# A change to a kernel

A Trainium2 kernel in raw Bass. Each change is traced through the code before it is run; then its result is given, and at the end why.

## The inputs

From the reference program:

~~~python
D_MODEL = 1024
BATCH = 1
SEQ = 512
DEPTH = 1
N_META = 16
GRID_W = 64
NA_WIN_ROWS = 8
NA_WIN_COLS = 16
NA_HEADS = 8
NA_HEAD_DIM = 64
NA_WIDTH = NA_HEADS * NA_HEAD_DIM
GLA_HEADS = 4
GLA_DK = 64
GLA_DV = 128
GLA_KW = GLA_HEADS * GLA_DK
GLA_VW = GLA_HEADS * GLA_DV
GLA_GATE_RANK = 16
GLA_GATE_TAU = 16.0
GLA_CHUNK = 64
MIX_WIDTH = NA_WIDTH + GLA_VW
IN_COLS = 3 * NA_WIDTH + 2 * GLA_KW + 2 * GLA_VW + 2 * GLA_GATE_RANK
D_FF = 2816
CONV_W = 3
RMS_EPS = 1e-6
HEAD_DIM = 64
ATTN_Q_HEADS = D_MODEL // (2 * HEAD_DIM)
ATTN_KV_HEADS = ATTN_Q_HEADS // 4
ATTN_GROUP = ATTN_Q_HEADS // ATTN_KV_HEADS
ATTN_WIDTH = ATTN_Q_HEADS * HEAD_DIM
KV_WIDTH = ATTN_KV_HEADS * HEAD_DIM
WINDOW = 128
BLOCK = 128
ROPE_THETA = 500000.0
ROT_DIM = HEAD_DIM // 4
RWKV_HEADS = D_MODEL // (2 * HEAD_DIM)
RWKV_WIDTH = RWKV_HEADS * HEAD_DIM
DECAY_RANK = 64
ICLR_RANK = 64
GATE_RANK = 128
N_BRANCH = 2
D_FF_2 = 4 * D_MODEL
PLE_DIM = 256
NORM_EPS = 1e-6
GN_EPS = 64e-5
O_Q = 0
def setup_inputs(seed=0):
    out = dict(first_inputs(seed))
    for name, value in second_inputs(seed + 1).items():
        if name != "x":
            out[name + "_2"] = value
    return out
def setup_inputs(seed=0):
    import zlib
    import numpy as np
    out = dict(_drawn_inputs(seed))
    spreads = {}
    factors = {'ffn_conv_b': 3.225,
     'norm_mix_2': 3.439,
     'q_norm_2': 8.0,
     'k_norm_2': 8.0,
     'sink_2': 8.0,
     'w2_2': 6.412,
     'k_k_2': 38.4,
     'k_a_2': 4.629,
     'lnx_w_2': 43.816,
     'lnx_b_2': 64.0,
     'norm_ple_2': 200.0,
     'norm_ffn_2': 8.0,
     'p_2': 6.623,
     'w_ple_gate_2': 8.0,
     'w_ple_2': 6.61}
    for name, (base, spread) in spreads.items():
        noise = np.random.default_rng([zlib.crc32(name.encode()), seed]).standard_normal(out[name].shape)
        drawn = base * np.exp(spread * noise) if base else spread * noise
        out[name] = __import__('jax').numpy.asarray(drawn.astype(out[name].dtype))
    for name, factor in factors.items():
        out[name] = (out[name] * factor).astype(out[name].dtype)
    return out
~~~

## The kernel

This version passes the check below. Parts that the changes do not touch are left out, as marked.

~~~python
import numpy as np
import concourse.bass as bass
from concourse import mybir
from contextlib import ExitStack
F32 = mybir.dt.float32
F32R = mybir.dt.float32r
U8 = mybir.dt.uint8
ALU = mybir.AluOpType
ACT = mybir.ActivationFunctionType
X = mybir.AxisListType.X
P = 128
D = 1024
KT = D // P
META = 16
GRID = 512
L = META + GRID
HALF = L // 2
NEAR = GRID + 2
SLOT = 256
EPS = 1e-6
# ... lines 21 to 26 left out
CH = 64
GATE_RANK = 16
DFF = 2816
FT = DFF // P
D_FF2 = 4096
HD = 64
NB = GRID // P
# ... lines 34 to 41 left out
for _name, _n in (("mix_pre", 8), ("na_gain", 4), ("gla_gain", 1), ("mix_post", 8), ("ffn_pre", 8),
                  ("ffn_post", 8), ("conv_b", 44), ("conv_w0", 44), ("conv_w1", 44), ("conv_w2", 44),
                  ("mix2", 8), ("mu", 14), ("w0", 8), ("a0", 8), ("k_k", 4), ("k_a", 4), ("r_k", 8),
                  ("lnx_w", 4), ("lnx_b", 4), ("ffn2", 8), ("ple", 8)):
# ... lines 46 to 50 left out
for _name, _n in (("ident", P), ("ones", P), ("head_ones", P), ("le", P), ("gt", P), ("ge", P), ("lt", P),
# ... lines 52 to 63 left out
def shape_constants():
# ... lines 65 to 74 left out
    put("ones", 1.0)
# ... lines 76 to 82 left out
    for at, first, count in ((1, 0, 3), (0, 0, 2), (3, 2, 2)):
# ... lines 84 to 107 left out
        self.n0, self.c0, self.count, self.tiles, self.before = n0, c0, count, tiles, before
# ... lines 109 to 117 left out
class Ring:
    def __init__(self, ctx, nc, tag):
        def sem(name):
            return nc.alloc_semaphore(f"{tag}_{name}")
        def sb(name, dt):
            return ctx.enter_context(nc.sbuf_tensor(f"{tag}_{name}", [P, 2, KT * SLOT], dt))
        self.raw, self.hi, self.lo = sb("w_raw", F32), sb("w_hi", F32R), sb("w_lo", F32R)
# ... lines 125 to 127 left out
        self.tile_done = sem("tile_done")
        self.tile_free = sem("tile_free")
        self.phases = []
    def phase(self, count, tiles=2):
        before = self.phases[-1] if self.phases else None
# ... lines 133 to 137 left out
def each_slot(eng, ph, body):
    def peeled(j):
        body(j, (ph.n0 + j) // 2, (ph.n0 + j) % 2)
    head = 2 + ph.n0 % 2
    pairs = (ph.count - head - 1) // 2
    if pairs < 2:
        for j in range(ph.count):
            peeled(j)
        return
    for j in range(head):
        peeled(j)
    with eng.Fori(0, pairs) as i:
        for r in range(2):
            body(head + 2 * i + r, (ph.n0 + head) // 2 + i, r)
    for j in range(head + 2 * pairs, ph.count):
        peeled(j)
def load_phase(sp, R, ph, src, size=KT * SLOT):
# ... lines 155 to 158 left out
    each_slot(sp, ph, load)
def hi_slot(act, nc, R, q, r, free, size=KT * SLOT):
    act.wait_ge(R.loaded[r], 16 * q + 16)
    if free is not None:
        act.wait_ge(R.tile_done, free)
    nc.scalar.activation(R.hi[:, r, 0:size], R.raw[:, r, 0:size], ACT.Copy).then_inc(R.hi_done, 1)
# ... lines 165 to 168 left out
def lo_slot(dve, nc, R, q, r, size=KT * SLOT):
    dve.wait_ge(R.hi_done, 2 * q + r + 1)
    nc.vector.tensor_tensor(R.lo[:, r, 0:size], R.raw[:, r, 0:size], R.hi[:, r, 0:size].bitcast(F32),
                            ALU.subtract).then_inc(R.split, 1)
def lo_next(dve, nc, R, ph, j, q, r):
    if isinstance(j, int) and j == ph.count - 1 and not ph.more:
        return
    lo_slot(dve, nc, R, q + r, 1 - r)
def three_pass(nc, out, w_hi, w_lo, u_hi, u_lo, start, stop):
    nc.tensor.matmul(out, w_hi, u_hi, start=start, stop=False)
    nc.tensor.matmul(out, w_lo, u_hi, start=False, stop=False)
    return nc.tensor.matmul(out, w_hi, u_lo, start=False, stop=stop)
def slots_in(R):
    return R.phases[-1].n0 + R.phases[-1].count
def hi_ahead(act, nc, R, ph, j, q, r):
    if isinstance(j, int) and ph.n0 + j + 2 >= slots_in(R):
        return
    hi_slot(act, nc, R, q + 1, r, ph.done(j))
def lo_ahead(dve, nc, R, ph, j, q, r):
# ... lines 188 to 194 stand in the diff
        t = ph.tiles * j + m
        if past(j, (len(outs) + ph.tiles - 1) // ph.tiles) or (isinstance(t, int) and t >= len(outs)):
            pe.wait_ge(R.tile_free, ph.c0 + t - len(outs) + 1)
        elif m == 0 and isinstance(j, int) and j == 0 and ph.c0:
            pe.wait_ge(R.tile_free, ph.c0)
        for part, (out, tok) in enumerate(outs[place]):
            for k, row in enumerate(rows):
                if ready and part == 0 and isinstance(t, int) and t == 0:
                    pe.wait_ge(ready[0], ready[1] + k + 1)
                at = k * cols + m * P
# ... lines 205 to 210 stand in the diff
            act.wait_ge(loaded[k // 2], 16)
        if k >= 2:
            act.wait_ge(free, k - 1)
        nc.scalar.activation(sq[:, k % 2, 0:tokens], x[:, k, :], ACT.Square).then_inc(squared, 1)
def norm_sum(pe, nc, ones, sq, squared, summed, outs):
    for k in range(KT):
        pe.wait_ge(squared, k + 1)
        for out, tok in outs:
            last = nc.tensor.matmul(out, ones, sq[:, k % 2, tok], start=k == 0, stop=k == KT - 1)
        last.then_inc(summed, 1)
def add_squares(pool, nc, sq, total, squared, added, n=0, count=KT - 1):
    for k in range(count):
        pool.wait_ge(squared, KT * n + k + 1)
        if k:
            pool.wait_ge(added, KT * n + k)
            nc.gpsimd.tensor_tensor(total, total, sq[:, k % 2, :], ALU.add).then_inc(added, 1)
        else:
            nc.gpsimd.tensor_copy(total, sq[:, k % 2, :]).then_inc(added, 1)
def sum_tokens(pe, nc, C, out, sq, n, groups, start, stop):
    for j in range(groups):
        last = nc.tensor.matmul(out[0:n, j:j + 1], sq[:, n * j:n * j + n], C("ones")[:, 0:1], start=start and j == 0, stop=stop and j == groups - 1)
    return last
def spread_tokens(pe, nc, C, outs, diag, n, groups):
    for j in range(groups):
        out = outs[j * len(outs) // groups]
        c0 = n * (j % (groups // len(outs)))
        last = nc.tensor.matmul(out[:, c0:c0 + n], C("ones")[0:n, :], diag[0:n, j, :], start=True, stop=True)
    return last
def on_diagonal(dve, nc, C, diag, values, n, groups):
    return nc.vector.tensor_tensor(diag[0:n], C("ident")[0:n, 0:n].unsqueeze(1).broadcast_to([n, groups, n]),
                                   values.unsqueeze(2).broadcast_to([n, groups, n]), ALU.mult)
def ahead_hi(act, nc, R, n, free):
    if n < slots_in(R):
        hi_slot(act, nc, R, n // 2, n % 2, free)
# ... lines 245 to 247 left out
def mixer_block(nc, io, C, PV, h, block, R, phases, u_hi, u_lo, acc):
    with ExitStack() as ctx:
        def sem(name):
            return nc.alloc_semaphore(f"m_{name}")
        def sb(name, shape, dt=F32):
            return ctx.enter_context(nc.sbuf_tensor(f"m_{name}", shape, dt))
        def gain(name, k=0):
            at = PARAMS[name][0] + k
            return PV[:, at:at + 1]
# ... lines 257 to 262 left out
        tmp = sb("tmp", [P, 2, 512])
# ... lines 264 to 270 left out
        bank = ctx.enter_context(nc.psum_tensor("m_bank", [P, 8, 512], F32))
# ... lines 272 to 277 left out
        sq = flat[:, 0:2 * L].rearrange("p (a b) -> p a b", a=2)
        unit, rs = flat[:, 2 * L:3 * L], flat[:, 3 * L:4 * L]
# ... lines 280 to 285 left out
        diag = state_flat[:, 0:5 * P].rearrange("p (a b) -> p a b", a=5)
        s = at_flat[:, 0:2 * ROW].rearrange("p (a b) -> p a b", a=2)
        pt = tmp[:].rearrange("p a b -> p (a b)")[:, 0:6 * P].rearrange("p (a b) -> p a b", a=2)
# ... lines 289 to 296 left out
        sq_sum = vg[:, 4, 0:L]
# ... lines 298 to 300 left out
        rows = lambda half, n: slice(64 * half, 64 * half + min(n, CH))
# ... lines 302 to 307 left out
        cut = META + GRID // 2
# ... lines 309 to 312 left out
        squared, summed, std_done, rs_done = sem("squared"), sem("summed"), sem("std_done"), sem("rs_done")
        normed, u_hi_done, u_done, const_loaded = sem("normed"), sem("u_hi_done"), sem("u_done"), sem("const_loaded")
# ... lines 315 to 325 left out
        s_done, s_read, mx_done, p_done, r_done = (sem(x) for x in ("s_done", "s_read", "mx_done", "p_done", "r_done"))
# ... lines 327 to 332 left out
        p_squared, sq_added = sem("p_squared"), sem("sq_added")
# ... lines 334 to 339 left out
        points += [(("scan", 0), 70)] + [(("states", t), 10) for t in range(5)] + [(("norm", 0), 50)]
# ... lines 341 to 343 left out
        for name, count in points:
# ... lines 345 to 356 left out
        def sum_heads(dve, t):
            n = size[t]
            dve.wait_ge(osq, t + 1)
            nc.vector.tensor_reduce(ssq[0:n, t, :], tmp[0:n, t % 2, :].rearrange("p (a b) -> p a b", a=4), X, ALU.add).then_inc(osq_sum, 1)
# ... lines 361 to 406 left out
        def _(pool):
# ... lines 408 to 419 left out
            add_squares(pool, nc, psq, sq_sum, p_squared, sq_added)
        @block.tensor
        def _(pe):
# ... lines 423 to 427 left out
            for k in range(KT):
                pe.wait_ge(u_done, k + 1)
                for r, c0, n, b in first_tiles:
# ... lines 431 to 434 left out
                    if k == KT - 1:
                        last.then_inc(R.tile_done, 1)
            pe.wait_ge(R.split, fm_gla.n0 + 2)
            for m in range(2):
# ... lines 439 to 445 left out
                last.then_inc(R.tile_done, 1)
            def token_tile(out, r, t):
                n, tk = size[t], tok[t]
                for k in range(KT):
# ... lines 450 to 455 left out
                    if k == KT - 1:
                        last.then_inc(R.tile_done, 1)
# ... lines 458 to 477 left out
            def products():
                for g in range(TILES):
                    n, m = slot_at(g)
                    r = n % 2
                    if m == 0:
                        pe.wait_ge(R.split, n + 1)
                    if g < FM:
                        pe.wait_ge(R.tile_free, fm_na.c0 + g)
                        for k in range(KT):
                            w = slice(k * SLOT + m * P, k * SLOT + m * P + P)
                            for left, right in ((R.hi, u_hi), (R.lo, u_hi), (R.hi, u_lo)):
                                start, stop = k == 0 and left is R.hi and right is u_hi, k == KT - 1 and right is u_lo
                                nc.tensor.matmul(bank[:, 6, 0:cut], left[:, r, w], right[:, k, 0:cut], start=start, stop=stop)
                                yield
                                last = nc.tensor.matmul(bank[:, 7, 0:GRID // 2], left[:, r, w], right[:, k, cut:L], start=start, stop=stop)
                                if stop:
                                    last.then_inc(R.tile_done, 1)
                                yield
                    else:
                        pe.wait_ge(R.tile_free, fm_na.c0 + (g if g == FM else g - 1))
                        yield from token_tile(bank[0:size[m], 6 + g % 2, 0:SLOT], r, m)
# ... lines 499 to 592 left out
            def half_products():
                for g in range(KT):
# ... lines 595 to 603 left out
                    for k in range(4):
                        c0 = 1024 * (m // 2) + k * SLOT + (m % 2) * P
                        for left, right in ((R.hi, u_hi), (R.lo, u_hi), (R.hi, u_lo)):
                            start, stop = k == 0 and left is R.hi and right is u_hi, k == 3 and right is u_lo
                            for i in range(2):
                                last = nc.tensor.matmul(bank[:, 6 + i, 0:HALF], left[:, r, c0:c0 + P], right[:, 4 + k, halves[i]],
                                                        start=start, stop=stop)
                                if stop and i == 1:
                                    last.then_inc(R.tile_done, 1)
# ... lines 613 to 634 left out
            def turn(i):
                count = near(i // NA_H)[1]
                pe.wait_ge(p_done, i + 1)
# ... lines 638 to 647 left out
            def values(i):
# ... lines 649 to 655 left out
                cols = slice(P * (hh // 2), P * (hh // 2) + P)
# ... lines 657 to 711 left out
        def _(act):
# ... lines 713 to 719 left out
            nc.scalar.activation(unit.rearrange("p (a b) -> p a b", a=2), bank[:, 4:6, 0:HALF], ACT.Sqrt,
                                 scale=1.0 / D, bias=EPS).then_inc(std_done, 1)
# ... lines 722 to 772 left out
            for t in range(5):
# ... lines 774 to 780 left out
                nc.scalar.activation(e_end[0:n, :, :].rearrange("p a b -> p (a b)"), bank[0:n, 3, :], ACT.Exp,
                                     scale=1.0 / 16).then_inc(e_done, 1)
# ... lines 783 to 814 left out
            def read_o(i):
# ... lines 816 to 820 left out
                nc.scalar.activation(gbuf(t)[:, hh // 2, c0:c0 + 64], bank[:, b, P + c0:P + c0 + 64], ACT.Copy,
                                     scale=rden[:, i:i + 1]).then_inc(o_read, 1)
# ... lines 823 to 874 left out
            for t in range(5):
                act.wait_ge(ot_done, t + 1)
                for f in range(4):
                    nc.scalar.activation(mixed_of(u_hi, f, t), turned_of(t, f), ACT.Copy,
                                         scale=gain("na_gain", f)).then_inc(mix_hi, 1)
# ... lines 880 to 888 left out
        def _(dve):
# ... lines 890 to 941 left out
            for t in range(5):
# ... lines 943 to 947 left out
                for d in range(2):
# ... lines 949 to 954 left out
                    cols = slice(min(n, CH) - 1, n, CH) if d == 0 else slice(0, n, CH)
# ... lines 956 to 1096 left out
def ffn_block(nc, io, C, PV, h, rms, block, R, into, out, groups, u_hi, u_lo, acc, before):
    with ExitStack() as ctx:
        def sem(name):
            return nc.alloc_semaphore(f"f_{name}")
        def sb(name, shape, dt=F32):
            return ctx.enter_context(nc.sbuf_tensor(f"f_{name}", shape, dt))
# ... lines 1103 to 1105 left out
        y_hi, y_lo = sb("y_hi", [P, 9, GRID], F32R), sb("y_lo", [P, 9, GRID], F32R)
        h_sq = sb("h_sq", [P, 2, L])
        T, TG = L // 6, 6
        diag = sb("diag", [P, TG, T])
        stat = sb("stat", [P, 2, TG])
# ... lines 1111 to 1113 left out
        bank = ctx.enter_context(nc.psum_tensor("f_bank", [P, 8, 512], F32))
        sq = c[:, 0, :, 0:GRID]
        sum_x = acc[:, :, 0:GRID]
        sq_sum = a[:, 0, 0, 0:GRID]
        sq_added = sem("sq_added")
        part = NEAR // 2
        halves = [slice(L - NEAR - 1, L - part), slice(L - part - 1, L)]
        outs = [[(bank[:, 2 * t + i, 0:part + 1], halves[i]) for i in range(2)] for t in range(4)]
# ... lines 1122 to 1126 left out
        u_hi_done, u_done, h_squared, h_summed = (sem(x) for x in ("u_hi_done", "u_done", "h_squared", "h_summed"))
        tok_sum, tok_std, tok_rs, tok_diag, row_done, row_read, centre = (
            sem(x) for x in ("tok_sum", "tok_std", "tok_rs", "tok_diag", "row_done", "row_read", "centre"))
        edges, convd, gelu_done, y_made, y_hi_done, y_done, acc_done = (
            sem(x) for x in ("edges", "convd", "gelu_done", "y_made", "y_hi_done", "y_done", "acc_done"))
        psquared, scaled, added = (sem(x) for x in ("psquared", "scaled", "added"))
# ... lines 1133 to 1185 left out
        def _(act):
# ... lines 1187 to 1200 left out
            def hidden(ph, t0, j, q, r):
                t = t0 + j
                for m in range(2):
# ... lines 1204 to 1206 left out
                    nc.scalar.activation(c[:, r, m, :], a[:, r, m, 0:NEAR], ACT.Identity,
                                         scale=column("conv_w1", FT * m + t), bias=column("conv_b", FT * m + t)).then_inc(centre, 1)
# ... lines 1209 to 1297 left out
def attention_block(nc, io, C, PV, h, zr, attn_t, stage, gate_pre, rms, block, R, qkv, mixed, gates, u_hi, u_lo, acc, before):
    with ExitStack() as ctx:
        def sem(name):
            return nc.alloc_semaphore(f"a_{name}")
        def sb(name, shape, dt=F32):
            return ctx.enter_context(nc.sbuf_tensor(f"a_{name}", shape, dt))
        def gain(name, k=0):
            at = PARAMS[name][0] + k
            return PV[:, at:at + 1]
        x = h[:, :, META:L]
        u_hi, u_lo = u_hi[:, :, 0:GRID], u_lo[:, :, 0:GRID]
        tmp = acc[:, :, 0:GRID]
# ... lines 1310 to 1322 left out
        bank = ctx.enter_context(nc.psum_tensor("a_bank", [P, 8, 512], F32))
        row_rs = rms[:, META:L]
        flat = lambda a: a.rearrange("p a b -> p (a b)")
        diag = flat(s[:])[:, 0:GRID].rearrange("p (a b) -> p a b", a=NB)
# ... lines 1327 to 1332 left out
        scaled, added, u_hi_done, u_done, x_squared, x_summed = (
            sem(x_) for x_ in ("scaled", "added", "u_hi_done", "u_done", "x_squared", "x_summed"))
        tok_sum, tok_std, tok_rs, tok_diag, row_done, row_read = (
            sem(x_) for x_ in ("tok_sum", "tok_std", "tok_rs", "tok_diag", "row_done", "row_read"))
# ... lines 1337 to 1340 left out
        s_done, s_read, s_sink, mx_done, p_done, r_done, t_done, pt_copied, o_done, o_read, ta, ta_read = (
# ... lines 1342 to 1381 left out
        def _(pe):
# ... lines 1383 to 1416 left out
            def products():
                for g in range(TILES):
                    m, r = g % 2, side_of(g)
                    if m == 0:
                        pe.wait_ge(R.split, mixed.n0 + g // 2 + 1)
                    pe.wait_ge(R.tile_free, mixed.c0 + max(g - 1, 0))
                    for k in range(KT):
                        at = k * SLOT + m * P
                        w_hi, w_lo = R.hi[:, r, at:at + P], R.lo[:, r, at:at + P]
                        nc.tensor.matmul(tile_bank(g), w_hi, u_hi[:, k, :], start=k == 0, stop=False)
                        yield
                        nc.tensor.matmul(tile_bank(g), w_lo, u_hi[:, k, :], start=False, stop=False)
                        yield
                        last = nc.tensor.matmul(tile_bank(g), w_hi, u_lo[:, k, :], start=False, stop=k == KT - 1)
                        if k == KT - 1:
                            last.then_inc(R.tile_done, 1)
                        yield
# ... lines 1434 to 1503 left out
        def _(act):
# ... lines 1505 to 1514 left out
            def qkv_slot(j, q, r):
                if j == 0:
                    act.wait_ge(tok_rs, 2)
                for t in range(NB):
                    act.wait_ge(R.tile_done, qkv.c0 + NB * j + t + 1)
                    nc.scalar.activation(tok[:, t, SLOT * j:SLOT * j + SLOT], bank[:, 4 + t, 0:SLOT], ACT.Copy,
                                         scale=pre[:, t:t + 1]).then_inc(R.tile_free, 1)
# ... lines 1522 to 1553 left out
            def read_o(i):
# ... lines 1555 to 1558 left out
                nc.scalar.activation(tok[:, n, hh * HD:hh * HD + HD], bank[:, 2 + i % 2, at:at + HD], ACT.Copy,
                                     scale=rden[:, i:i + 1]).then_inc(o_read, 1)
# ... lines 1561 to 1692 left out
def rwkv_block(nc, io, C, PV, zr, rw_t):
    with ExitStack() as ctx:
        def sem(name):
            return nc.alloc_semaphore(f"r_{name}")
        def sb(name, shape, dt=F32):
            return ctx.enter_context(nc.sbuf_tensor(f"r_{name}", shape, dt))
# ... lines 1699 to 1710 left out
        sg, rate, cum, before = (sb(n, [P, GRID]) for n in ("sg", "rate", "cum", "before"))
# ... lines 1712 to 1726 left out
        stat = reset[:, 0:16 * NB].rearrange("p (a b c) -> p a b c", a=2, b=NB)
        bank = ctx.enter_context(nc.psum_tensor("r_bank", [P, 8, 512], F32))
# ... lines 1729 to 1733 left out
        side_done, side_read, summed, c_done, e_done, kd1, kd_done, tt_done, bonus_done = (
            sem(n) for n in ("side_done", "side_read", "summed", "c_done", "e_done", "kd1", "kd_done", "tt_done", "bonus_done"))
        a_done, a_read, x_init, z_done, z_read, p_done, x_done, pt_done, xt_done = (
# ... lines 1737 to 1778 left out
        def _(pe):
# ... lines 1780 to 1812 left out
            def attention(u):
# ... lines 1814 to 1817 left out
                def products(left, right, b, at, hh, half, out):
                    for t in range(NB):
                        for h, f, o in zip(hh, half, out):
                            tk = slice(P * t + CH * f, P * t + CH * f + CH)
                            last = nc.tensor.matmul(bank[o, b + h, at + t * CH:at + t * CH + CH], left[hp(h), d, tk],
                                                    right[hp(h), d, tk], start=True, stop=True)
                    return last
# ... lines 1825 to 1845 left out
            def level_products(u, k):
                if k == 1:
                    pe.wait_ge(a_read, 6 * u + 3)
                else:
                    pe.wait_ge(x_done, (NX - 1) * u + k - 1)
                block_products(lambda hh, half, t: bank[swap(hh, half), 4 + hh, t * CH:t * CH + CH],
                               lambda hh, half, t: ab_t[hp(half), hh, t, :], lambda hh, half, t: x[hp(half), hh, t, :]).then_inc(z_done, 1)
            def update(u, k):
# ... lines 1854 to 1858 left out
                if k < NX:
                    block_products(lambda hh, half, t: bank[hp(half), 2 + hh, t * CH:t * CH + CH],
                                   lambda hh, half, t: x_t[swap(hh, half), hh, t, :],
                                   lambda hh, half, t: z[swap(hh, half), hh, t, :]).then_inc(p_done, 1)
# ... lines 1863 to 1983 left out
        def _(act):
            def rates(u):
# ... lines 1986 to 1990 left out
                nc.scalar.activation(sg[:], bank[:, 6 + n % 2, :], ACT.Tanh, scale=0.5, bias=half_w0[:, 4 * d + fi:4 * d + fi + 1]).then_inc(side_read, 1)
                act.wait_ge(side_done, n + 2)
                nc.scalar.activation(rate[:], bank[:, 7 - n % 2, :], ACT.Tanh, scale=0.5, bias=half_a0[:, 4 * d + fi:4 * d + fi + 1]).then_inc(side_read, 1)
                act.wait_ge(side_read, n + 1)
                nc.scalar.activation(sg[:], sg[:], ACT.Identity, scale=0.5, bias=0.5).then_inc(sg_done, 1)
            def decays(u):
                act.wait_ge(c_done, u + 1)
                nc.scalar.activation(e_neg[:], cum[:], ACT.Exp, scale=KAPPA).then_inc(e_done, 1)
                nc.scalar.activation(e_pos[:], cum[:], ACT.Exp, scale=-KAPPA).then_inc(e_done, 1)
                nc.scalar.activation(before[:], before[:], ACT.Exp, scale=-KAPPA).then_inc(e_done, 1)
# ... lines 2001 to 2031 left out
            for fi in range(RW_FI):
                if fi >= 2:
                    act.wait_ge(ksum, fi - 1)
                nc.scalar.activation(bz[:, fi % 2, :], zr[:, K_ + fi, :], ACT.Square, scale=column("k_k", fi)).then_inc(sqk, 1)
            for fi in range(RW_FI):
                act.wait_ge(ksum, fi + 1)
                nc.scalar.activation(rw_t[:, fi, :], bank[:, fi, :], ACT.Sqrt).then_inc(kstd, 1)
# ... lines 2039 to 2041 left out
            nc.scalar.activation(zr[:, 13, :], zr[:, 13, :], ACT.Tanh, scale=0.5).then_inc(gate_tanh, 1)
            act.wait_ge(gate_tanh, 1)
            nc.scalar.activation(zr[:, 13, :], zr[:, 13, :], ACT.Identity, scale=0.5, bias=0.5).then_inc(gate_sig, 1)
# ... lines 2045 to 2068 left out
            for t in range(NB):
# ... lines 2070 to 2072 left out
                nc.scalar.activation(tiles(bz[:, t % 2, :]), zr[:, V_:V_ + RW_FI, t * P:t * P + P], ACT.Square).then_inc(ysq, 1)
            act.wait_ge(var, NB)
            nc.scalar.activation(stat[:, 1], stat[:, 1], ACT.Sqrt, scale=1.0 / HD, bias=GN_EPS).then_inc(gstd, 1)
            for fi in range(RW_FI):
# ... lines 2077 to 2079 left out
                nc.scalar.activation(bz[:, fi % 2, :], bank[:, 6 + fi % 2, :], ACT.Identity, scale=column("lnx_w", fi),
                                     bias=column("lnx_b", fi)).then_inc(scaled, 1)
        @block.vector
        def _(dve):
            def sums(u):
                fi, d = unit(u)
                dve.wait_ge(sg_done, u + 1)
                if u:
                    dve.wait_ge(e_done, 3 * u)
                nc.vector.tensor_tensor_scan(cum[:], reset[:], sg[:], 0.0, ALU.mult, ALU.add).then_inc(summed, 1)
            def decay_sums(u):
                fi, d = unit(u)
                dve.wait_ge(summed, 3 * fi + d + 1)
                if d == 0:
                    nc.vector.tensor_tensor(before[:], cum[:], sg[:], ALU.subtract).then_inc(c_done, 1)
                else:
                    total = chunked(cum[:])[:, :, CH - 1:CH].broadcast_to([P, NCH, CH])
                    nc.vector.tensor_tensor(chunked(before[:]), total, chunked(cum[:]), ALU.subtract).then_inc(summed, 1)
                    dve.wait_ge(summed, 3 * fi + 3)
# ... lines 2099 to 2122 left out
            def scale(u):
# ... lines 2124 to 2187 left out
            def inverse_lengths(fi):
                dve.wait_ge(kmax, fi + 1)
                nc.vector.reciprocal(rw_t[:, fi, :], rw_t[:, fi, :]).then_inc(krec, 1)
# ... lines 2191 to 2204 left out
            sums(0)
# ... lines 2206 to 2209 left out
            scale(0)
            scale_bonus(0)
            scale_reads(0)
            for u in range(NU):
                attention(u)
                more = u + 1 < NU
                for k in range(1, LEVELS):
                    if k < NX:
                        dve.wait_ge(p_done, (NX - 1) * u + k)
                        nc.vector.copy_predicated(changed_in(x, k, u % 2), level(u % 2, k), changed_out(2, k, u % 2)).then_inc(x_done, 1)
# ... lines 2220 to 2231 left out
                    if more and k == 1:
                        sums(u + 1)
# ... lines 2234 to 2238 left out
                    elif more and k == 4:
                        scale(u + 1)
# ... lines 2241 to 2257 left out
            per_head = lambda k, t: stat[:, k, t, :].rearrange("p (a b) -> p a b", a=4)
            over_head = lambda k, t: per_head(k, t).unsqueeze(3).broadcast_to([P, 4, 2, HD])
            dve.wait_ge(y0_read, NU)
            for t in range(NB):
# ... lines 2262 to 2268 left out
                nc.vector.tensor_scalar(stat[:, 0, t, :], stat[:, 0, t, :], 1.0 / HD, None, ALU.mult).then_inc(mean, 1)
                dve.wait_ge(mean, 2 * t + 2)
                nc.vector.tensor_tensor(y(t), y(t), over_head(0, t), ALU.subtract).then_inc(centred, 1)
# ... lines 2272 to 2274 left out
            nc.vector.reciprocal(stat[:, 1], stat[:, 1]).then_inc(grs, 1)
# ... lines 2276 to 2284 left out
def merge_block(nc, io, C, PV, h, attn_t, rw_t, gate_pre):
    with ExitStack() as ctx:
        def sem(name):
            return nc.alloc_semaphore(f"g_{name}")
        def sb(name, shape, dt=F32):
            return ctx.enter_context(nc.sbuf_tensor(f"g_{name}", shape, dt))
        def gain(name, k=0):
            at = PARAMS[name][0] + k
            return PV[:, at:at + 1]
        R = Ring(ctx, nc, "g")
        GROUPS = D_FF2 // D
        up = R.phase(4, 4)
        out = R.phase(4)
        ff1, ff2 = [], []
        for _ in range(GROUPS):
            ff1.append(R.phase(4))
            ff2.append(R.phase(4))
        ple = R.phase(1, 8)
        pgate = R.phase(4)
        x = h[:, :, META:L]
        u_hi, u_lo = sb("u_hi", [P, KT, GRID], F32R), sb("u_lo", [P, KT, GRID], F32R)
# ... lines 2306 to 2327 stand in the diff
        @block.sync
        def _(sp):
            def load_up(j, q, r):
                if j >= 2:
                    sp.wait_ge(R.split, j - 1)
                sp.dma_start(R.raw[:, r, :], io["w_up"][j, :, :]).then_inc(R.loaded[r], 16)
                if j == 1:
                    for k in range(4):
                        sp.dma_start(branch[:, 4 * k:4 * k + 4, :], gate_pre[:, 4 * k:4 * k + 4, :]).then_inc(gate_loaded[k], 16)
            each_slot(sp, up, load_up)
            sp.dma_start(p_raw[:], io["p"]).then_inc(p_loaded, 16)
            load_phase(sp, R, out, io["w_out"])
            for g in range(GROUPS):
                load_phase(sp, R, ff1[g], io["w_ff1"][4 * g:4 * g + 4])
                load_phase(sp, R, ff2[g], io["w_ff2"][4 * g:4 * g + 4])
            load_phase(sp, R, ple, io["w_ple"])
            load_phase(sp, R, pgate, io["w_ple_gate"])
            for t in range(KT):
                sp.wait_ge(x_done, t + 1)
                sp.dma_start(io["out"][:, t, :], x[:, t, :]).then_inc(stored, 16)
            sp.wait_ge(stored, 16 * KT)
        @block.gpsimd
# ... lines 2350 to 2383 stand in the diff
                    if j >= 1:
                        tile(2 * j - 2)
                        tile(2 * j - 1)
                each_slot(act, ph, slot)
# ... lines 2388 to 2399 stand in the diff
                nc.scalar.activation(y_hi[:, 4 * b:4 * b + 4, :], branches[b][:], ACT.Copy).then_inc(split_hi, 1)
            hi_slot(act, nc, R, 0, 0, None)
            def up_slot(j, q, r):
                hi_next(act, nc, R, up, j, q, r)
                act.wait_ge(gate_loaded[j], 16)
                for t in range(4 * j, 4 * j + 4):
                    nc.scalar.activation(branch[:, t, :], branch[:, t, :], ACT.Sigmoid).then_inc(gate_open, 1)
                if j >= 2:
                    for t in range(4 * (j - 2), 4 * (j - 2) + 4):
# ... lines 2409 to 2468 stand in the diff
                                        ALU.subtract).then_inc(split_lo, 1)
            lo_slot(dve, nc, R, 0, 0)
            def up_slot(j, q, r):
                lo_next(dve, nc, R, up, j, q, r)
                for m in range(4):
                    t = 4 * j + m
                    dve.wait_ge(R.tile_done, up.c0 + t + 1)
                    dve.wait_ge(gate_open, t + 1)
                    nc.vector.tensor_tensor(branch[:, t, :], bank[:, m, :], branch[:, t, :], ALU.mult).then_inc(R.tile_free, 1)
                if j >= 2:
                    for t in range(4 * (j - 2), 4 * (j - 2) + 4):
                        dve.wait_ge(R.tile_free, up.c0 + KT + t + 1)
                        nc.vector.tensor_tensor(branch[:, t, :], branch[:, t, :], branch[:, KT + t, :], ALU.add).then_inc(both, 1)
                    for t in range(4 * (j - 2), 4 * (j - 2) + 4):
# ... lines 2483 to 2507 stand in the diff
                    dve.wait_ge(R.tile_done, ple.c0 + t + 1)
# ... lines 2509 to 2519 stand in the diff
            each_slot(dve, pgate, pgate_slot)
class Consts:
    def __init__(self, t):
        self.all = t
    def __call__(self, name):
        at, n = CONSTS[name]
        return self.all[:, at:at + n]
def two_layers(nc, io):
    with ExitStack() as ctx:
        C = Consts(ctx.enter_context(nc.sbuf_tensor("consts", [P, N_CONSTS], F32)))
        PV = ctx.enter_context(nc.sbuf_tensor("params", [P, N_PARAMS], F32))
        h = ctx.enter_context(nc.sbuf_tensor("h", [P, KT, L], F32))
        rms = ctx.enter_context(nc.sbuf_tensor("rms", [P, L], F32))
        gate_pre = nc.dram_tensor("gate_pre", (P, 2 * KT, GRID), F32).ap()
        late = ExitStack()
        before = nc.snapshot_sems()
        with ExitStack() as shared:
# ... lines 2537 to 2544 left out
            u_hi, u_lo = (shared.enter_context(nc.sbuf_tensor(n, [P, KT, L], F32R)) for n in ("u_hi", "u_lo"))
            acc = shared.enter_context(nc.sbuf_tensor("acc", [P, KT, L], F32))
            block = shared.enter_context(nc.Block())
            after_mixer = mixer_block(nc, io, C, PV, h, block, R, mixer, u_hi, u_lo, acc)
            after_ffn = ffn_block(nc, io, C, PV, h, rms, block, R, into, out, groups, u_hi, u_lo, acc, after_mixer)
            attn_t, rw_t = (ctx.enter_context(nc.sbuf_tensor(n, [P, 4, GRID], F32, side="right")) for n in ("attn_t", "rw_t"))
            zr = late.enter_context(nc.sbuf_tensor("zr", [P, 14, GRID], F32, side="right"))
            attention_block(nc, io, C, PV, h, zr, attn_t, rw_t, gate_pre, rms, block, R, qkv, mixed, gates, u_hi, u_lo, acc, after_ffn)
# ... lines 2553 to 2560 left out
def _slots(w, rows=KT, cols=SLOT):
    r, n = w.shape
    assert r == rows * P and n % cols == 0
    return np.ascontiguousarray(w.reshape(rows, P, n // cols, cols).transpose(2, 1, 0, 3).reshape(n // cols, P, rows * cols))
def _columns(*vectors):
    return np.concatenate([np.asarray(v).reshape(-1, P).T for v in vectors], axis=1)
def pack(inputs):
# ... lines 2568 to 2572 left out
    z = np.pad(w[:, 3072:3104], ((0, 0), (0, SLOT - 32)))
# ... lines 2574 to 2576 left out
    pairs = np.concatenate([wf[:, :DFF].reshape(D, FT, 1, P), wf[:, DFF:].reshape(D, FT, 1, P)], axis=2)
    a["w_ffn_in"] = _slots(pairs.reshape(D, 2 * DFF))
    wo = i["w_ffn_out"][0]
    a["w_ffn_out"] = np.concatenate([_slots(np.pad(wo[g * D:(g + 1) * D], ((0, max(0, (g + 1) * D - DFF)), (0, 0)))) for g in range(3)])
# ... lines 2581 to 2595 left out
    q = w2[:, 0:512].reshape(D, 2, 4, HD).transpose(0, 2, 1, 3).reshape(D, 512)
# ... lines 2597 to 2605 left out
    a["w_ff2"] = np.concatenate([_slots(i["w_ff2_2"][0][g * D:(g + 1) * D]) for g in range(4)])
# ... lines 2607 to 2611 left out
def kernel(**inputs):
# ... lines 2613 to 2624 left out
    return np.ascontiguousarray(out.transpose(2, 1, 0).reshape(1, GRID, D))
~~~

## The check

Each version is built for the chip and then run in the instruction-level simulator with its race detector on. The run must end, and the outputs must be finite and agree with the reference within bounds. A version can fail by a data race, a semaphore race, a deadlock, NaN or inf, wrong values, a read of memory that it has not written, or a refusal by the build. The simulator fills memory that was never written with NaN and refuses most reads of bytes that still belong to an earlier tile.

## Change 1, to the kernel above

~~~diff
--- before.py
+++ after.py
@@ -188,7 +188,7 @@
     if isinstance(j, int) and ph.n0 + j + 2 >= slots_in(R):
         return
     lo_slot(dve, nc, R, q + 1, r)
-def gemm_slot(pe, nc, R, ph, j, q, r, u_hi, u_lo, outs, rows=range(KT), cols=SLOT, ready=None):
+def gemm_slot(pe, nc, R, ph, j, q, r, u_hi, u_lo, outs, rows=range(KT), cols=SLOT, ready=None, then=None):
     pe.wait_ge(R.split, 2 * q + r + 1)
     for m in range(ph.tiles):
         place = (r * ph.tiles + m) % len(outs)
@@ -205,6 +205,8 @@
                 last = three_pass(nc, out, R.hi[:, r, at:at + P], R.lo[:, r, at:at + P],
                                   u_hi[:, row, tok], u_lo[:, row, tok], k == 0, k == len(rows) - 1)
         last.then_inc(R.tile_done, 1)
+        if then:
+            then(m)
 def norm_square(act, nc, x, sq, free, squared, tokens, loaded):
     for k in range(KT):
         if k % 2 == 0:
@@ -2306,22 +2308,24 @@
         y_hi, y_lo = sb("y_hi", [P, KT, GRID], F32R), sb("y_lo", [P, KT, GRID], F32R)
         branch = sb("branch", [P, 2 * KT, GRID])
         p_raw = sb("p_raw", [P, 2, GRID])
-        sq, std, rs = branch[:, 8:10, :], branch[:, 10, :], branch[:, 11, :]
-        sq_sum_t = sb("sq_sum", [P, GRID])
-        sq_sum = sq_sum_t[:]
-        tmp = branch[:, 12:16, :]
+        p_hi, p_lo = sb("p_hi", [P, 2, GRID], F32R), sb("p_lo", [P, 2, GRID], F32R)
+        sq = branch[:, 8:10, :]
+        rows = sb("rows", [P, 3, GRID])
+        sq_sum, rs, diag = rows[:, 0, :], rows[:, 1, :], rows[:, 2, :].rearrange("p (a b) -> p a b", a=NB)
+        stat_t = sb("stat", [P, NB])
+        stat = stat_t[:]
         bank = ctx.enter_context(nc.psum_tensor("g_bank", [P, 8, 512], F32))
         whole = slice(0, GRID)
         outs = [[(bank[:, b, :], whole)] for b in range(4)]
         NORMS = {1: "ffn2", 2: "ple"}
         sq_added = sem("sq_added")
-        squared, summed, std_done, rs_done, normed, u_hi_done, u_done = (
-            sem(n) for n in ("squared", "summed", "std_done", "rs_done", "normed", "u_hi_done", "u_done"))
+        squared, tok_sum, tok_std, tok_rs, tok_diag, row_done, row_read, u_hi_done, u_done = (
+            sem(n) for n in ("squared", "tok_sum", "tok_std", "tok_rs", "tok_diag", "row_done", "row_read", "u_hi_done", "u_done"))
         split_hi, split_lo, gate_open, both, m_hi, m_done = (
             sem(n) for n in ("split_hi", "split_lo", "gate_open", "both", "m_hi", "m_done"))
         gate_loaded = [sem(f"gate_loaded{k}") for k in range(4)]
-        relu_hi, relu_sq, relu_done, p_loaded, p_hi, p_done, ple_read, ple_gated, x_done, stored = (
-            sem(n) for n in ("relu_hi", "relu_sq", "relu_done", "p_loaded", "p_hi", "p_done", "ple_read", "ple_gated", "x_done", "stored"))
+        relu_hi, relu_sq, relu_done, p_loaded, p_hi_done, p_done, gated, ple_gated, x_done, stored = (
+            sem(n) for n in ("relu_hi", "relu_sq", "relu_done", "p_loaded", "p_hi_done", "p_done", "gated", "ple_gated", "x_done", "stored"))
         branches = (attn_t, rw_t)
         flat = lambda a, t: a[:, bass.ds(t, 1), :].rearrange("p o n -> p (o n)")
         block = ctx.enter_context(nc.Block())
@@ -2350,34 +2354,48 @@
         def _(pool):
             for n in range(2):
                 if n:
-                    pool.wait_ge(summed, n)
-                add_squares(pool, nc, sq, sq_sum, squared, sq_added, n, KT)
+                    pool.wait_ge(tok_sum, n)
+                add_squares(pool, nc, sq, sq_sum, squared, sq_added, n)
         @block.tensor
         def _(pe):
-            def norm(n):
-                pe.wait_ge(sq_added, KT * n)
-                nc.tensor.matmul(bank[:, 4, :], C("ones"), sq_sum, start=True, stop=True).then_inc(summed, 1)
-            def products(ph, hi, lo, rows=range(KT), cols=SLOT, ready=None):
-                each_slot(pe, ph, lambda j, q, r: gemm_slot(pe, nc, R, ph, j, q, r, hi, lo, outs, rows, cols, ready))
+            def sums(n):
+                pe.wait_ge(sq_added, (KT - 1) * n)
+                sum_tokens(pe, nc, C, bank[:, 4, :], sq_sum, P, NB, True, False)
+                pe.wait_ge(squared, KT * n)
+                sum_tokens(pe, nc, C, bank[:, 4, :], sq[:, (KT - 1) % 2, :], P, NB, False, True).then_inc(tok_sum, 1)
+            def spread(n):
+                pe.wait_ge(tok_diag, n)
+                spread_tokens(pe, nc, C, [bank[:, 5, :]], diag, P, NB).then_inc(row_done, 1)
+            def products(ph, hi, lo, rows=range(KT), cols=SLOT, ready=None, then=None):
+                each_slot(pe, ph, lambda j, q, r: gemm_slot(pe, nc, R, ph, j, q, r, hi, lo, outs, rows, cols, ready,
+                                                            then and (lambda m: then(j, m))))
+            def after_first(j, m):
+                if j == 0:
+                    (sums, spread)[m](1)
+            def after_ple(j, m):
+                if m == 3:
+                    sums(2)
+            def after_gate(j, m):
+                if j == 0 and m == 0:
+                    spread(2)
             pe.wait_ge(split_lo, 2)
             each_slot(pe, up, lambda j, q, r: gemm_slot(pe, nc, R, up, j, q, r, y_hi, y_lo, outs,
                                                        range(4 * (j // 2), 4 * (j // 2) + 4), 512))
             products(out, u_hi, u_lo, ready=(m_done, 0))
-            norm(1)
             for g in range(GROUPS):
-                products(ff1[g], u_hi, u_lo, ready=(u_done, 0) if g == 0 else None)
-                products(ff2[g], y_hi, y_lo, ready=(relu_done, KT * g))
+                products(ff1[g], y_hi, y_lo, ready=(u_done, 0) if g == 0 else None, then=after_first if g == 0 else None)
+                products(ff2[g], u_hi, u_lo, ready=(relu_done, KT * g))
             pe.wait_ge(p_done, 1)
-            products(ple, y_hi, y_lo, range(2), D)
-            norm(2)
-            products(pgate, u_hi, u_lo, ready=(u_done, KT))
+            products(ple, p_hi, p_lo, range(2), D, then=after_ple)
+            products(pgate, y_hi, y_lo, ready=(u_done, KT), then=after_gate)
         @block.scalar
         def _(act):
             def squares(n, ph):
                 def tile(t):
                     act.wait_ge(R.tile_free, ph.c0 + t + 1)
+                    nc.scalar.activation(y_hi[:, t, :], x[:, t, :], ACT.Copy, scale=gain(NORMS[n], t)).then_inc(u_hi_done, 1)
                     if t >= 2:
-                        act.wait_ge(sq_added, KT * (n - 1) + t - 1)
+                        act.wait_ge(sq_added, (KT - 1) * (n - 1) + t - 1)
                     nc.scalar.activation(sq[:, t % 2, :], x[:, t, :], ACT.Square).then_inc(squared, 1)
                 def slot(j, q, r):
                     hi_next(act, nc, R, ph, j, q, r)
@@ -2388,12 +2406,10 @@
                 tile(KT - 2)
                 tile(KT - 1)
             def norm(n):
-                act.wait_ge(summed, n)
-                nc.scalar.activation(std, bank[:, 4, :], ACT.Sqrt, scale=1.0 / D, bias=EPS).then_inc(std_done, 1)
-            def norm_hi(n):
-                for k in range(KT):
-                    act.wait_ge(normed, KT * (n - 1) + k + 1)
-                    nc.scalar.activation(u_hi[:, k, :], tmp[:, k % 4, :], ACT.Copy).then_inc(u_hi_done, 1)
+                act.wait_ge(tok_sum, n)
+                nc.scalar.activation(stat, bank[:, 4, 0:NB], ACT.Sqrt, scale=1.0 / D, bias=EPS).then_inc(tok_std, 1)
+                act.wait_ge(row_done, n)
+                nc.scalar.activation(rs, bank[:, 5, :], ACT.Copy).then_inc(row_read, 1)
             def weights(ph):
                 each_slot(act, ph, lambda j, q, r: hi_next(act, nc, R, ph, j, q, r))
             for b in range(2):
@@ -2409,60 +2425,54 @@
                         act.wait_ge(both, t + 1)
                         nc.scalar.activation(u_hi[:, t, :], branch[:, t, :], ACT.Copy).then_inc(m_hi, 1)
             each_slot(act, up, up_slot)
+            act.wait_ge(p_loaded, 16)
+            nc.scalar.activation(p_hi[:], p_raw[:], ACT.Copy).then_inc(p_hi_done, 1)
             squares(1, out)
-            norm(1)
-            norm_hi(1)
             for g in range(GROUPS):
                 def relu_slot(j, q, r, g=g):
                     hi_next(act, nc, R, ff1[g], j, q, r)
+                    if g == 0 and j == 0:
+                        norm(1)
                     for m in range(2):
                         t = 2 * j + m
-                        act.wait_ge(R.tile_done, ff1[g].c0 + t + 1)
-                        if KT * g + t >= 4:
-                            act.wait_ge(relu_done, KT * g + t - 3)
-                        nc.scalar.activation(branch[:, 4 + t % 4, :], bank[:, (2 * r + m) % 4, :], ACT.Relu).then_inc(R.tile_free, 1)
                         act.wait_ge(R.tile_free, ff1[g].c0 + t + 1)
-                        nc.scalar.activation(y_hi[:, t, :], branch[:, 4 + t % 4, :], ACT.Square).then_inc(relu_hi, 1)
+                        nc.scalar.activation(u_hi[:, t, :], branch[:, 4 + t % 4, :], ACT.Square).then_inc(relu_hi, 1)
                 each_slot(act, ff1[g], relu_slot)
                 if g < GROUPS - 1:
                     weights(ff2[g])
             squares(2, ff2[-1])
-            act.wait_ge(p_loaded, 16)
-            nc.scalar.activation(y_hi[:, 0:2, :], p_raw[:], ACT.Copy).then_inc(p_hi, 1)
             weights(ple)
             norm(2)
-            norm_hi(2)
             def pgate_slot(j, q, r):
                 hi_next(act, nc, R, pgate, j, q, r)
                 for m in range(2):
                     t = 2 * j + m
-                    act.wait_ge(R.tile_done, pgate.c0 + t + 1)
-                    nc.scalar.activation(branch[:, 8 + t, :], bank[:, (2 * r + m) % 4, :], ACT.Sigmoid).then_inc(R.tile_free, 1)
-            act.wait_ge(u_done, 2 * KT)
+                    act.wait_ge(R.tile_free, pgate.c0 + t + 1)
+                    nc.scalar.activation(branch[:, 8 + t, :], branch[:, 8 + t, :], ACT.Sigmoid).then_inc(gated, 1)
             each_slot(act, pgate, pgate_slot)
         @block.vector
         def _(dve):
             def norm(n):
-                dve.wait_ge(std_done, n)
-                nc.vector.reciprocal(rs, std).then_inc(rs_done, 1)
-                dve.wait_ge(rs_done, n)
-                for k in range(KT + 1):
-                    if k < KT:
-                        if k >= 4:
-                            dve.wait_ge(u_done, KT * (n - 1) + k - 3)
-                        nc.vector.scalar_tensor_tensor(tmp[:, k % 4, :], x[:, k, :], gain(NORMS[n], k), rs, ALU.mult, ALU.mult).then_inc(normed, 1)
-                    if k:
-                        dve.wait_ge(u_hi_done, KT * (n - 1) + k)
-                        nc.vector.tensor_tensor(u_lo[:, k - 1, :], tmp[:, (k - 1) % 4, :], u_hi[:, k - 1, :].bitcast(F32),
-                                                ALU.subtract).then_inc(u_done, 1)
-            def add_to_x(ph):
+                dve.wait_ge(tok_std, n)
+                nc.vector.reciprocal(stat, stat).then_inc(tok_rs, 1)
+                dve.wait_ge(tok_rs, n)
+                on_diagonal(dve, nc, C, diag, stat, P, NB).then_inc(tok_diag, 1)
+            def add_to_x(ph, n=None):
+                def low(t):
+                    dve.wait_ge(u_hi_done, KT * (n - 1) + t + 1)
+                    nc.vector.scalar_tensor_tensor(y_lo[:, t, :], x[:, t, :], gain(NORMS[n], t), y_hi[:, t, :].bitcast(F32),
+                                                   ALU.mult, ALU.subtract).then_inc(u_done, 1)
                 def slot(j, q, r):
                     lo_next(dve, nc, R, ph, j, q, r)
                     for m in range(2):
                         t = 2 * j + m
                         dve.wait_ge(R.tile_done, ph.c0 + t + 1)
                         nc.vector.tensor_tensor(x[:, t, :], bank[:, (2 * r + m) % 4, :], x[:, t, :], ALU.add).then_inc(R.tile_free, 1)
+                        if n and t:
+                            low(t - 1)
                 each_slot(dve, ph, slot)
+                if n:
+                    low(KT - 1)
             for b in range(2):
                 dve.wait_ge(split_hi, b + 1)
                 nc.vector.tensor_tensor(y_lo[:, 4 * b:4 * b + 4, :], branches[b][:], y_hi[:, 4 * b:4 * b + 4, :].bitcast(F32),
@@ -2483,25 +2493,31 @@
                         dve.wait_ge(m_hi, t + 1)
                         nc.vector.tensor_tensor(u_lo[:, t, :], branch[:, t, :], u_hi[:, t, :].bitcast(F32), ALU.subtract).then_inc(m_done, 1)
             each_slot(dve, up, up_slot)
-            add_to_x(out)
-            norm(1)
+            dve.wait_ge(p_hi_done, 1)
+            nc.vector.tensor_tensor(p_lo[:], p_raw[:], p_hi[:].bitcast(F32), ALU.subtract).then_inc(p_done, 1)
+            add_to_x(out, 1)
             for g in range(GROUPS):
                 def relu_slot(j, q, r, g=g):
                     lo_next(dve, nc, R, ff1[g], j, q, r)
+                    if g == 0 and j == 0:
+                        norm(1)
+                        dve.wait_ge(row_read, 1)
                     for m in range(2):
                         t = 2 * j + m
                         a = branch[:, 4 + t % 4, :]
+                        dve.wait_ge(R.tile_done, ff1[g].c0 + t + 1)
+                        if KT * g + t >= 4:
+                            dve.wait_ge(relu_hi, KT * g + t - 3)
+                        nc.vector.scalar_tensor_tensor(a, bank[:, (2 * r + m) % 4, :], 0.0, rs, ALU.max, ALU.mult).then_inc(R.tile_free, 1)
                         dve.wait_ge(R.tile_free, ff1[g].c0 + t + 1)
                         nc.vector.tensor_tensor(branch[:, 12 + t % 4, :], a, a, ALU.mult).then_inc(relu_sq, 1)
                         dve.wait_ge(relu_sq, KT * g + t + 1)
                         dve.wait_ge(relu_hi, KT * g + t + 1)
-                        nc.vector.tensor_tensor(y_lo[:, t, :], branch[:, 12 + t % 4, :], y_hi[:, t, :].bitcast(F32),
+                        nc.vector.tensor_tensor(u_lo[:, t, :], branch[:, 12 + t % 4, :], u_hi[:, t, :].bitcast(F32),
                                                 ALU.subtract).then_inc(relu_done, 1)
                 each_slot(dve, ff1[g], relu_slot)
                 dve.wait_ge(R.tile_free, ff1[g].end())
-                add_to_x(ff2[g])
-            dve.wait_ge(p_hi, 1)
-            nc.vector.tensor_tensor(y_lo[:, 0:2, :], p_raw[:], y_hi[:, 0:2, :].bitcast(F32), ALU.subtract).then_inc(p_done, 1)
+                add_to_x(ff2[g], 2 if g == GROUPS - 1 else None)
             def ple_slot(j, q, r):
                 lo_next(dve, nc, R, ple, j, q, r)
                 for t in range(KT):
@@ -2509,11 +2525,14 @@
                     nc.vector.tensor_copy(branch[:, t, :], bank[:, (8 * r + t) % 4, :]).then_inc(R.tile_free, 1)
             each_slot(dve, ple, ple_slot)
             norm(2)
+            dve.wait_ge(row_read, 2)
             def pgate_slot(j, q, r):
                 lo_next(dve, nc, R, pgate, j, q, r)
                 for m in range(2):
                     t = 2 * j + m
-                    dve.wait_ge(R.tile_free, pgate.c0 + t + 1)
+                    dve.wait_ge(R.tile_done, pgate.c0 + t + 1)
+                    nc.vector.tensor_tensor(branch[:, 8 + t, :], bank[:, (2 * r + m) % 4, :], rs, ALU.mult).then_inc(R.tile_free, 1)
+                    dve.wait_ge(gated, t + 1)
                     nc.vector.tensor_tensor(branch[:, t, :], branch[:, t, :], branch[:, 8 + t, :], ALU.mult).then_inc(ple_gated, 1)
                     dve.wait_ge(ple_gated, t + 1)
                     nc.vector.tensor_tensor(x[:, t, :], branch[:, t, :], x[:, t, :], ALU.add).then_inc(x_done, 1)
~~~

### Trace

1. The diff, hunk by hunk.
 - `gemm_slot` gains `then`, called after each tile's `tile_done` increment.
 - Merge buffers: `p_hi`, `p_lo`, `rows` (holding `sq_sum`, `rs`, `diag`) and `stat` are added; `std`, `tmp` and the old `sq_sum` go. Semaphores `tok_*`, `row_*`, `p_hi_done` and `gated` appear.
 - Pool: `add_squares` is called without `KT`, so `count` falls to its default `KT - 1`.
 - PE: `sums` (bank 4), `spread` (bank 5), and hooks inside ff1[0], ple and pgate. ff1 reads `y_hi/y_lo`, and ff2 reads `u_hi/u_lo`.
 - ACT: the unnormalised `y_hi` is made in `squares`; `norm` makes `stat` and `rs`; relu keeps only its Square.
 - DVE: `low(t)`, `on_diagonal`, a fused max and multiply by `rs`, and the scaling of pgate by `rs`.

2. The slots. up has n0 = 0, out 4, ff1[0] 8, ff2[3] 36, ple 40 and pgate 41. With count 4, `pairs` is at most (4 - 2 - 1) // 2 = 0, so `each_slot` peels every trip and `j` is an int. The tests `j == 0` are therefore Python tests. In `products` the inner `lambda m: then(j, m)` is built inside the call for that `j`, so it binds the right value.

3. Does the hook in ff1[0] close a cycle? Tile 0 waits for `u_done` 1 to 8. DVE gives these in `low(0)`..`low(7)`, each after `u_hi_done` t + 1, which ACT gives in `tile(t)` after `tile_free` out.c0 + t + 1. None of these needs ff1. After tile 0, `sums(1)` waits for `sq_added` 7 and `squared` 8. ACT then computes `stat`, DVE takes the reciprocal and fills `diag`, PE passes `tok_diag` 1 and spreads, and ACT copies bank 5 to `rs`. Tile 1 of ff1[0] lies between `sums` and `spread`, uses bank 1, and its free count was covered by tile 0's wait on `tile_free` c0. The first normalisation moves.

4. Banks 4 and 5. In bank 4 the first `sum_tokens` has start only at j = 0. Columns 1 to 3 then find their bits clear and overwrite, and the second call adds to all four, as the Trainium skill's PSUM page states for `first_mm`. In bank 5 four closed groups each have start and stop on disjoint columns 0, 128, 256 and 384. A later start clears bits, not data. ACT reads only after `row_done`, which follows the last product. PE does not write bank 4 again before it has passed `tok_diag` 1, which descends from ACT's Sqrt.

5. Operands. The relu instruction reads one PSUM tensor (`bank`) and one SBUF tensor (`rs`) on VectorE, and writes SBUF. max(a, 0) * rs equals relu(a * rs) because rs is positive. `low` computes x * gain - y_hi from SBUF. GpSimd touches only `sq` and `sq_sum`, both in SBUF. All are legal for their engines.

6. Reuse of `y_hi` and `u_hi`. `y_hi` is rewritten in `squares(1)` after `tile_free` for out tile t, so the up products that read it have completed. ff1 in all four groups reads it, and `squares(2)` rewrites it only after a tile of ff2[3], behind ff1[3] on PE. `u_hi` is rewritten by the relu after a tile of ff1[g] is free, behind the products of out or ff2[g-1]. `p_hi/p_lo` are separate and are guarded by `p_loaded`, `p_hi_done` and `p_done`.

7. Space. Merge tensors: ring 49152, u and y 65536, `branch` 32768, `p_raw` 4096, `p_hi/p_lo` 8192, `rows` 6144, `stat` 16, together 165904 bytes. Outside: h 16896, rms 2112, attn_t and rw_t 16384, params 291 * 4 = 1164. The sum is 202460 bytes, before `consts`, whose full width is left out; seven printed names take 3584. About 208 KiB is usable, so the printed parts fit with about 6,800 bytes over and the total cannot be formed.

8. The pool counts, round 0. The call is now `add_squares(pool, nc, sq, sq_sum, squared, sq_added, n)`, so the loop runs k = 0..6. With n = 0 the k = 0 copy raises `sq_added` to 1; k = 1 waits for 1 and k = 6 waits for 6, ending at 7. ACT's guard for t = 7 is (KT - 1) * 0 + 6 = 6, and PE waits for 7. All agree.

9. Round 1 on the pool. `pool.wait_ge(tok_sum, 1)` passes. At k = 0, `squared` must reach KT + 1 = 9, which ACT's `tile(0)` of `squares(2)` gives; the copy raises `sq_added` from 7 to 8. At k = 1 `squared` must reach 10, given by `tile(1)`. Then the helper runs `pool.wait_ge(added, KT * n + k)`, that is 8 * 1 + 1 = 9. Does anything else raise `sq_added`? Only the two instructions in `add_squares` do, and the merge's semaphore is its own `sem("sq_added")`. It stands at 8.

10. Is the helper altered? `add_squares` is printed whole and no hunk touches it. Its stride per round is `KT`, which matched the old call's count of `KT` (8 increments in round 0, then 1, then a wait for 9). The new callers on PE and ACT use the stride `KT - 1`, and the helper's own wait does not. The value needed is one above the value that can exist.

11. What follows: GpSimd stops for good at round 1, k = 1. ACT's `tile(2)` waits for 7 + 1 = 8 and passes; `tile(3)` waits for 7 + 2 = 9 and stops. PE's `sums(2)` would need 14. With ACT stopped, the later `u_hi_done` and the weight halves for ple never come, so DVE and PE stop too.

12. The remaining places, briefly. pgate's `gated` and `tile_free` waits pair up tile by tile, and `spread(2)` after pgate tile 0 mirrors step 3. In `branch`, blocks 8:10 (`sq`), 4:8 and 12:16 stay apart during ff1, and PE has read `sq` for norm 2 before pgate's scaled tiles overwrite blocks 8 and 9.

13. Weighing. No unordered access or illegal operand shows before ff2[3], and the space question rests on unseen constants. The pool's wait for 9 against a maximum of 8 depends on no schedule. The forecast is a hang during the second normalisation in the merge block.

Verdict before the run: it deadlocks (chance of passing: 3 in 100).

### Result

The version deadlocked.

~~~text
DeadlockException: Deadlock detected!
simulate(): machine quiescent with 19 timeline(s) still parked — deadlock:
  core 0 I-16447: parked on SemWait { wait: SyncWait { sync_type: semaphore, id: 103, ant_name: Some("g_w_split"), wait_mode: sem_ge_imm, wait_value: Some(41), wait_reg: None }, receive_overhead_ns: 0 }
  core 0 I-16496: parked on SemWait { wait: SyncWait { sync_type: semaphore, id: 106, ant_name: Some("g_sq_added"), wait_mode: sem_ge_imm, wait_value: Some(9), wait_reg: None }, receive_overhead_ns: 35 }
  core 0 I-18597: parked on SemWait { wait: SyncWait { sync_type: semaphore, id: 103, ant_name: Some("g_w_split"), wait_mode: sem_ge_imm, wait_value: Some(41), wait_reg: None }, receive_overhead_ns: 12 }
  core 0 I-19145: parked on SemWait { wait: SyncWait { sync_type: semaphore, id: 106, ant_name: Some("g_sq_added"), wait_mode: sem_ge_imm, wait_value: Some(9), wait_reg: None }, receive_overhead_ns: 8 }
  core 0 I-19727: parked on SemWait { wait: SyncWait { sync_type: semaphore, id: 114, ant_name: Some("g_u_hi_done"), wait_mode: sem_ge_imm, wait_value: Some(13), wait_reg: None }, receive_overhead_ns: 7 }
[cut]
~~~

## Trying a fix

Steps 9 to 11 found it: both `g_sq_added` waits for 9 are the pool's and ACT's `tile(3)`; `g_u_hi_done` 13 is DVE's `low(4)`, and a `g_w_split` wait for 41 is PE's ple slot. The message is cut. The helper's `added` stride must follow `count`; `squared` keeps `KT`.

~~~diff
--- before.py
+++ after.py
@@ -225,5 +225,5 @@
         pool.wait_ge(squared, KT * n + k + 1)
         if k:
-            pool.wait_ge(added, KT * n + k)
+            pool.wait_ge(added, count * n + k)
             nc.gpsimd.tensor_tensor(total, total, sq[:, k % 2, :], ALU.add).then_inc(added, 1)
         else:
~~~

Round 1 on the pool now waits for 8 to 13 and ends at 14, the count that `sums(2)` needs; ACT's guards of 8 to 13 agree. With n = 0 nothing changes, so the printed mixer call is untouched. The new risk is small; what stays untried is the second normalisation after it: `spread(2)`, the rewrite of `rs`, and the `gated` handshake in pgate. Their waits pair up, so a pass is likely. Chance of passing: 91 in 100.

The patched version passed the check.

The run confirms the cure: round 1 of the pool now reaches 14, and the second normalisation behind it, `spread(2)` and the `gated` handshake included, completes with values within bounds in the simulator; the patched version was not run on a chip. The wait still orders each add after the one before it, so no order is added and nothing of the change is given up. No printed call shows another place to mend; a call of the helper in left-out lines cannot be read here, and only the passing run speaks for it.

## Why change 1 failed

The deciding rule is the code's arithmetic: only the instructions in `add_squares` raise `added`, so the wait there may ask only for what they have raised before it. A stride per round above the increments per round makes it hang, and a smaller one can let it pass before the add that it stands for. Before the change the merge call passed `KT` as the count, which equalled the stride; in the mixer's call n = 0 makes the stride drop out.

A chip would hang too (not run): the Trainium skill's page on hangs names unsatisfiable semaphore waits as a cause.

The trace in hindsight. Steps 9 and 10 decided the case and hold, and the message bears out the chain of step 11. Step 7 rested on the left-out width of `consts`; the failing run was built and reached the simulator, which settles the space for the build. The stop lay in round 1, so the failing run had already gone through the first normalisation of steps 3 and 4. The reuse in steps 6 and 12 is settled for the simulator by the patched version, which differs only in the helper's wait and showed no second fault.

To carry over. When a call changes how many trips a shared helper makes per round, recompute every cumulative semaphore target at the second round, inside the helper as well as at its callers, because round 0 hides a wrong stride.
